# A change to a kernel

A Trainium2 kernel in raw Bass. Each change is traced through the code before it is run; then its result is given, and at the end why.

## The inputs

From the reference program:

~~~python
D_MODEL = 1024
BATCH = 1
SEQ = 256
DEPTH = 2
GRID_W = 64
CTX_LEN = 256
EPS = 1e-6
N_MOD = 9
DN_HEADS = 4
DN_HEAD_DIM = 128
DN_WIDTH = DN_HEADS * DN_HEAD_DIM
CONV_WIDTH = 3
DN_CHUNK = 64
DIFF_HEADS = 4
DIFF_QK_DIM = 64
DIFF_V_DIM = 2 * DIFF_QK_DIM
DIFF_WIDTH = DIFF_HEADS * DIFF_V_DIM
Q_BLOCK = 128
ROPE_BASE = 10000.0
RET_HEADS = 8
RET_KEY_DIM = D_MODEL // RET_HEADS
RET_VALUE_DIM = 2 * RET_KEY_DIM
RET_V_WIDTH = RET_HEADS * RET_VALUE_DIM
RET_CHUNK = 64
D_FF = 2816
N_AB_LAYERS = (DEPTH + 1) // 2
N_RET_LAYERS = DEPTH // 2
AB_SIZES = [DN_WIDTH] * 4 + [2 * DN_HEADS] * 2 + [DIFF_WIDTH] * 3
AB_IN = sum(AB_SIZES)
RET_SIZES = [RET_HEADS * RET_KEY_DIM] * 2 + [RET_V_WIDTH] * 2
RET_IN = sum(RET_SIZES)
kernel_name = "hybrid_deltanet_diffattn_retention_macaron_dit"
F32 = jnp.float32
~~~

The reference program's inputs, by name, type and shape:

~~~text
x: float32 [1, 256, 1024]
c: float32 [1, 1024]
ctx: float32 [1, 256, 1024]
c_ctx: float32 [1024]
ada_w: float32 [2, 1024, 9216]
ada_b: float32 [2, 9216]
norm_w: float32 [2, 3, 1024]
final_norm_w: float32 [1024]
ffn_w_in: float32 [2, 2, 1024, 5632]
ffn_w_out: float32 [2, 2, 2816, 1024]
ab_w_in: float32 [1, 1024, 3600]
ab_conv_w: float32 [1, 3, 1536]
dn_A_log: float32 [1, 2, 4]
dn_dt_bias: float32 [1, 2, 4]
dn_norm_w: float32 [1, 128]
diff_lambda: float32 [1, 4, 64]
diff_subln_w: float32 [1, 128]
ab_w_out: float32 [1, 1024, 1024]
ret_w_in: float32 [1, 1024, 6144]
ret_decay_logit: float32 [1, 2, 8]
ret_w_out: float32 [1, 2048, 1024]
~~~

## The kernel

This version passes the check below. Parts that the changes do not touch are left out, as marked.

~~~python
import math
import numpy as np
import concourse.bass as bass
from concourse import mybir
F32 = mybir.dt.float32
F32R = mybir.dt.float32r
BF16 = mybir.dt.bfloat16
ALU = mybir.AluOpType
ACT = mybir.ActivationFunctionType
AX = mybir.AxisListType
P = 128
D = 1024
KD = D // P
SEQ = 256
T = 2 * SEQ
# ... lines 16 to 23 left out
CTX, LAT = slice(0, SEQ), slice(SEQ, T)
NEG = -1.0e30
LEVELS = 7
C_ID, C_ONE, C_TRIF, C_TRIB, C_CUTF, C_CUTB, C_ROTD, C_ROTR = range(8)
# ... lines 28 to 70 left out
        self.sem, self.n, self.i, self.k = sem, 0, 0, 0
    def inc(self, instruction, by=1):
# ... lines 73 to 86 left out
def build(nc, a):
    sems = {}
    def sem(name):
        if name not in sems:
            sems[name] = nc.alloc_semaphore(name)
        return sems[name]
# ... lines 93 to 102 left out
    x, _ = put("x", [P, KD, T])
    h_parts, at_h = put("h_parts", [P, 2, KD, T], F32R)
    h_lo, h_hi = h_parts[:, 0], h_parts[:, 1]
    w_raw = [put(f"w_raw{i}", [P, 2048])[0] for i in range(2)]
    w_hi, w_lo = [None, None], [None, None]
    w_hi[0], at_ring = put("w_hi0", [P, 2048], F32R)
    w_lo[0], _ = put("w_lo0", [P, 2048], F32R)
    w_hi[1], _ = put("w_hi1", [P, 2048], F32R)
    w_lo[1], _ = put("w_lo1", [P, 2048], F32R)
    ada_w, at_ada = put("ada_w", [P, 2, D])
    silu_c, _ = put("silu_c", [P, 2, D])
    ada_product, _ = put("ada_product", [P, D], BF16)
    at_r = cursor[0]
    cursor[0] += 72 * 1024
    sil, at_sil = put("sil", [P, 2, T])
    prod, at_prod = put("prod", [P, 2, T])
    const, _ = put("const", [P, NCONST])
    mcol, _ = put("mcol", [P, 2, NADA])
    mbias, _ = put("mbias", [P, NADA])
    norm_g, _ = put("norm_g", [P, 7, KD])
    mod, _ = put("mod", [P, 6, 3, 2, KD])
    mod_tmp, _ = put("mod_tmp", [P, 2, KD])
    conv_w, _ = put("conv_w", [P, 12, 3])
    vecs, _ = put("vecs", [P, 8])
    gate_in, _ = put("gate_in", [P, 2, 32])
    small, _ = put("small", [P, 512])
    hid_parts, _ = put("hid_parts", [P, 2, FA, T], F32R, at=at_r)
    hid_lo, hid_hi = hid_parts[:, 0], hid_parts[:, 1]
    ada0, _ = put("ada0", [P, KD, D], at=at_r)
    c_cols = small[:, 440:440 + 2 * KD]
    KB = 1024
    dn, _ = put("dn", [P, 4, DNH, T], at=at_r)
    df, _ = put("df", [P, 3 * DFH, T], at=at_r + 32 * KB)
    df_v, _ = put("df_v", [P, NT, DFH, P], at=at_r + 56 * KB)
    df_o, _ = put("df_o", [P, NT, DFH, P], at=at_r + 64 * KB)
    k_tok, _ = put("k_tok", [P, NT, DNH, P], at=at_r + 32 * KB)
    v_tok, _ = put("v_tok", [P, NT, DNH, P], at=at_r + 40 * KB)
    dn_sq, _ = put("dn_sq", [P, 2, DNH, T], at=at_r + 48 * KB)
# ... lines 141 to 143 left out
    for c in range(2):
        s0 = spots[10 * c:10 * c + 10]
# ... lines 146 to 159 left out
    levels, _ = put("levels", [P, LEVELS * P], at=at_r + 64 * KB)
    g_sums, _ = put("g_sums", [P, 3, 32], at=at_r + 68 * KB)
    g_rest, _ = put("g_rest", [P, 2, 32], at=at_r + 68 * KB + 512)
    g_exps, _ = put("g_exps", [P, 2, 32], at=at_r + 69 * KB)
    dn_o, _ = put("dn_o", [P, NT, DNH, P], at=at_r + 16 * KB)
    y_dn, _ = put("y_dn", [P, DNH, T], at=at_r)
    o_sq, _ = put("o_sq", [P, NT * DNH, P], at=at_r + 8 * KB)
    df_sq, _ = put("df_sq", [P, NT * DFH, P], at=at_r)
    y_df, _ = put("y_df", [P, DFH, T], at=at_h + 24 * KB)
    rq, _ = put("rq", [P, RH, SEQ], at=at_r)
    rk, _ = put("rk", [P, RH, T], at=at_r + 8 * KB)
    rv, _ = put("rv", [P, NT, 2 * D], at=at_r + 24 * KB)
    rg, _ = put("rg", [P, 16, SEQ], at=at_r + 56 * KB)
    ry_span, _ = put("ry_span", [P, 4, 16, SEQ], F32R, at=at_r + 8 * KB)
    ry_parts = ry_span[:, 0:4:3]
    ry_lo, ry_hi = ry_span[:, 0], ry_span[:, 3]
    rc, _ = put("rc", [P, 12 * SEQ], at=at_ada)
# ... lines 177 to 180 left out
    r_square, _ = put("r_square", [P, 2 * SEQ], at=at_h + 28 * KB)
    ps = nc.alloc_psum_tensor("ps", [P, 8, 512], F32)
    NRM = 4
    def c_(i):
        return const[:, i * P:(i + 1) * P]
    ident, ones = c_(C_ID), c_(C_ONE)
    def over(ap, n):
        return ap.unsqueeze(1).to_broadcast([P, n, ap.shape[1]])
    def spread(ap, n):
        return ap.unsqueeze(2).to_broadcast([P, ap.shape[1], n])
    runs = []
    def run(name, n, elems, source):
        s0 = sum(r[2] for r in runs)
# ... lines 194 to 206 left out
    run("diff", 6, 2048, tiles("w_ab", 0))
# ... lines 208 to 213 left out
    run("retq", 4, 2048, tiles("w_ret", 0))
    run("retk", 4, 2048, tiles("w_ret", 4))
# ... lines 216 to 219 left out
    R = {r[0]: r for r in runs}
    STEPS = sum(r[2] for r in runs)
    ELEMS = [r[3] for r in runs for _ in range(r[2])]
    def walk(eng, name, body, tallies=(), skip=0, unrolled=False):
        _, s0, n, _, _ = R[name]
# ... lines 225 to 227 left out
        if looped >= 2:
# ... lines 229 to 236 left out
            first = skip + 2 * looped
        else:
            first = skip
# ... lines 240 to 245 left out
    step_done = sem("step_done")
    acc_free = sem("acc_free")
# ... lines 248 to 251 left out
    sq_ready = sem("sq_ready")
    sq_added = sem("sq_added")
    ssq_done = sem("ssq_done")
    root_done = sem("root_done")
    inverse_done = sem("inverse_done")
    rstd_done = sem("rstd_done")
    mod_ready = sem("mod_ready")
# ... lines 259 to 261 left out
    h_lo_done = sem("h_lo_done")
    ada_ready = [sem(f"ada_ready{i}") for i in range(2)]
    ada_dot = sem("ada_dot")
# ... lines 265 to 271 stand in the diff
        for part, nf in (("a", FA), ("b", FB)):
            ups_before[f"up{j}{part}"] = count
            count += nf
    RESIDENT = 9
    ADA_SHIFT = KD
    ADA_START = 2 * KD
    c_loaded, x_loaded = sem("c_loaded"), sem("x_loaded")
    ada0_ready, ada0_done = [sem(f"ada0_ready{k}") for k in range(KD)], sem("ada0_done")
    def sp_program(sp):
# ... lines 281 to 294 left out
        for name, s0, n, elems, source in runs:
# ... lines 296 to 300 left out
            first = 0
            if s0 == 0:
                load(0, 0, 0, wait=False)
                load(1, 1, 1, wait=False)
                first = 2
# ... lines 306 to 313 left out
        for half in range(2):
# ... lines 315 to 319 left out
    def pool_program(pool):
        def tile(t, slot, wait=True):
            if wait:
                pool.wait_ge(ada_dot, 2 * t - 2)
            index = t if isinstance(t, int) and t < ADA_SHIFT else t - ADA_START + ADA_SHIFT
# ... lines 325 to 339 left out
    def split_hi(act, s, slot, elems):
        act.wait_ge(raw_ready[slot], 8 * (s - slot) + 16)
        if not (isinstance(s, int) and s < 2):
            act.wait_ge(step_done, s - 1)
        act.activation(w_hi[slot][:, 0:elems], w_raw[slot][:, 0:elems], ACT.Copy).then_inc(hi_ready, 1)
    def act_up(act, name, cols):
        n = cols.stop - cols.start
        u0 = ups_before[name] - ups_before["up3a"]
        def body(s, slot, r, ahead):
            act.wait_ge(step_done, s + 1)
# ... lines 350 to 352 left out
            else:
                act.activation(sil[:, slot, 0:n], ps[:, 2 * slot, cols], ACT.Silu).then_inc(silu_done, 1)
            if ahead:
                split_hi(act, s + 2, slot, ahead)
            act.wait_ge(acc_free, s + 3)
            if cols == LAT:
                act.activation(sil[:, slot, 0:n], sil[:, slot, 0:n], ACT.Silu).then_inc(silu_done, 1)
# ... lines 360 to 362 left out
        walk(act, name, body, unrolled=cols == LAT)
    def act_plain(act, name):
        def body(s, slot, r, ahead):
            if ahead:
# ... lines 367 to 375 stand in the diff
            if r >= 2:
                act.wait_ge(ssq_done, r - 1)
        elif not (isinstance(r, int) and r < 2):
            act.wait_ge(sq_added, adds_before(norm) + r - 2)
        out = sil[:, 0, 0:n] if norm != "n00" and isinstance(r, int) and r == 0 else prod[:, slot, 0:n]
        act.activation(out, x[:, bass.ds(r, 1), cols].rearrange("p a n -> p (a n)"),
# ... lines 382 to 390 stand in the diff
                split_hi(act, s + 2, slot, ahead)
# ... lines 392 to 397 stand in the diff
        act.activation(norm_columns(norm, t0, 0), ps[:, NRM, t0:NT], ACT.Sqrt, bias=vecs[:, 2:3],
                       scale=scale).then_inc(root_done, 1)
    def act_modulate(act, norm):
        k, base_c = norms.index(norm), chunks_before[norm]
        def one(c, b):
            act.wait_ge(normed, base_c + c + 1)
            if not (isinstance(c, int) and base_c + c < 2):
                act.wait_ge(h_lo_done, base_c + c - 1)
            for st, cols in live(norm):
                last = act.activation(sil[:, b, cols], prod[:, b, cols], ACT.Identity,
                                      bias=mod[:, k, 1, st, bass.ds(c, 1)], scale=mod[:, k, 0, st, bass.ds(c, 1)])
            last.then_inc(shifted, 1)
            act.wait_ge(shifted, base_c + c + 1)
            cols = streams_of(norm)
            act.activation(h_hi[:, bass.ds(c, 1), cols].rearrange("p a n -> p (a n)"), sil[:, b, cols],
                           ACT.Copy).then_inc(h_hi_done, 1)
        one(0, 0)
        one(1, 1)
        with act.Fori(0, (KD - 2) // 2) as i:
            for b in range(2):
                one(2 * i + 2 + b, b)
# ... lines 419 to 421 left out
        return ((1, LAT),) if norm in ("n12", "fin") else ((0, CTX), (1, LAT))
    ALL = slice(0, T)
    def scalar_program(act):
# ... lines 425 to 434 left out
        split_hi(act, 1, 1, ELEMS[1])
        act_modulate(act, "n00")
        act_up(act, "up0a", ALL)
# ... lines 438 to 461 stand in the diff
        act_modulate(act, "n12")
        act_up(act, "up3a", LAT)
        act_plain(act, "down3a")
# ... lines 465 to 468 left out
    def split_lo(dve, s, slot, elems):
        dve.wait_ge(hi_ready, s + 1)
        dve.tensor_tensor(w_lo[slot][:, 0:elems], w_raw[slot][:, 0:elems], w_hi[slot][:, 0:elems].bitcast(F32),
                          ALU.subtract).then_inc(lo_ready, 1)
    def ada_tile(dve, t, slot):
        dve.wait_ge(ada_ready[slot], 8 * ((t if isinstance(t, int) and t < ADA_SHIFT else t - ADA_START + ADA_SHIFT) - slot) + 16)
        for st in range(2):
            if not (isinstance(t, int) and t == 0 and st == 0):
                dve.wait_ge(ada_dot, 2 * t + st)
            dve.scalar_tensor_tensor(out=ada_product[:], in0=ada_w[:, slot, :], scalar=1.0, in1=silu_c[:, st, :],
                                     op0=ALU.mult, op1=ALU.mult, accum_out=mcol[:, st, bass.ds(t, 1)]) \
               .then_inc(ada_dot, 1)
    ada_next = [0]
    def dve_up(dve, name, cols, ada):
        u0, t0 = ups_before[name], ada_next[0]
        n = cols.stop - cols.start
        def body(s, slot, r, ahead):
            if cols == LAT:
                dve.wait_ge(lat_copied, u0 - ups_before["up3a"] + r + 1)
                parts = sil[:, slot, :].rearrange("p (u t) -> p u t", u=2)
                dve.tensor_tensor(parts, ps[:, 2 * slot:2 * slot + 2, LAT], parts, ALU.add).then_inc(acc_free, 1)
# ... lines 490 to 495 left out
            else:
# ... lines 497 to 499 left out
                dve.tensor_tensor(prod[:, slot, 0:n], sil[:, slot, 0:n], ps[:, 2 * slot + 1, cols], ALU.mult) \
                   .then_inc(acc_free, 1)
# ... lines 502 to 504 left out
            dve.tensor_tensor(hid_lo[:, bass.ds(r, 1), cols].rearrange("p a n -> p (a n)"), prod[:, slot, 0:n],
                              hid_hi[:, bass.ds(r, 1), cols].rearrange("p a n -> p (a n)").bitcast(F32),
                              ALU.subtract).then_inc(hidden_lo, 1)
            for q in range(ada):
                ada_tile(dve, t0 + ada * r + q, (t0 + q) % 2)
        walk(dve, name, body, skip=2)
        ada_next[0] += ada * R[name][2]
    def dve_down(dve, name, norm_gate, streams, ada, norm=None):
# ... lines 513 to 524 stand in the diff
                if n and streams is not BOTH:
                    order_v.inc(last)
                    order_v.wait_by(dve)
                last = dve.scalar_tensor_tensor(out=xc, in0=ps[:, 2 * slot, cols],
                                                scalar=mod[:, k, 2, st, bass.ds(r, 1)], in1=xc,
                                                op0=ALU.mult, op1=ALU.add)
# ... lines 531 to 542 stand in the diff
        def bias(m):
            return over(mbias[:, t + m * KD:t + (m + 1) * KD], 2)
        dve.wait_ge(ada_dot, 2 * (t + 3 * KD)) if norm != "n00" else None
        order_v.inc(dve.tensor_tensor(mod_tmp[:], mcol[:, :, t + KD:t + 2 * KD], bias(1), ALU.add))
        order_v.wait_by(dve)
        order_v.inc(dve.scalar_tensor_tensor(out=mod[:, k, 0], in0=mod_tmp[:], scalar=1.0,
                                             in1=over(norm_g[:, k, :], 2), op0=ALU.add, op1=ALU.mult))
        dve.tensor_tensor(mod[:, k, 1], mcol[:, :, t:t + KD], bias(0), ALU.add).then_inc(mod_ready, 1)
        order_v.wait_by(dve)
    def dve_gate(dve, norm):
# ... lines 553 to 556 left out
        order_v.wait_by(dve)
        order_v.inc(dve.tensor_scalar(mod[:, k, 2], mod_tmp[:], 1.0 if k % 3 == 1 else 0.5, None, ALU.mult))
        order_v.wait_by(dve)
    def norm_columns(norm, t0, at):
# ... lines 561 to 571 stand in the diff
        def normalise(c, b):
            if not (isinstance(c, int) and base_c + c < 2):
                dve.wait_ge(shifted, base_c + c - 1)
            dve.tensor_tensor(prod[:, b, cols], flat(x, c), ps[:, NRM, cols], ALU.mult).then_inc(normed, 1)
        def lo_part(c, b):
            dve.wait_ge(h_hi_done, base_c + c + 1)
            dve.tensor_tensor(flat(h_lo, c), sil[:, b, cols], flat(h_hi, c).bitcast(F32), ALU.subtract) \
               .then_inc(h_lo_done, 1)
        normalise(0, 0)
        normalise(1, 1)
        with dve.Fori(0, (KD - 2) // 2) as i:
            for b in range(2):
                lo_part(2 * i + b, b)
                normalise(2 * i + 2 + b, b)
        lo_part(KD - 2, 0)
        lo_part(KD - 1, 1)
        dve.wait_ge(h_lo_done, base_c + KD)
    BOTH = ((0, CTX), (1, LAT))
    ONLY = ((1, LAT),)
    def vector_program(dve):
        dve.memset(vecs[:, 2:3], EPS).then_inc(sem("eps_set"), 1)
        dve.memset(vecs[:, 3:4], 0.0).then_inc(sq_added, 1)
        for slot in range(2):
            dve.memset(sil[:, slot], 0.0).then_inc(acc_free, 1)
# ... lines 596 to 607 left out
        ada_next[0] = ADA_START
        dve.wait_ge(ada_dot, 2 * ADA_START)
        dve_mod(dve, "n00")
        dve_modulate(dve, "n00")
        dve_up(dve, "up0a", ALL, 2)
# ... lines 613 to 646 stand in the diff
        dve_mod(dve, "n12")
        dve_inverse(dve, "n12", 2)
        dve_modulate(dve, "n12")
        dve_gate(dve, "n12")
        dve_up(dve, "up3a", LAT, 0)
        dve_down(dve, "down3a", "n12", ONLY, 0)
# ... lines 653 to 659 stand in the diff
            if c % (KD // 2) == KD // 2 - 1:
                last.then_inc(sem("out_ready"), 1)
    def products(pe, out, slot, off, nk, rhs_hi, rhs_lo, first=True, last=True):
        for k in range(nk):
            hi = w_hi[slot][:, off + k * P:off + (k + 1) * P]
            lo = w_lo[slot][:, off + k * P:off + (k + 1) * P]
            pe.matmul(out, lo, rhs_hi(k), start=first and k == 0, stop=False)
            pe.matmul(out, hi, rhs_lo(k), start=False, stop=False)
            mm = pe.matmul(out, hi, rhs_hi(k), start=False, stop=last and k == nk - 1)
        return mm
    def pe_ready(pe, s):
        pe.wait_ge(lo_ready, s + 1)
        pe.wait_ge(acc_free, s + 1)
    def joint_products(pe, out, slot, off, parts, start, stop):
        pe.matmul(out, w_hi[slot][:, off:off + P], parts, start=start, stop=stop, skip_group_check=True)
        return pe.matmul(out[:, LAT], w_lo[slot][:, off:off + P], parts[:, 1], start=False, stop=stop,
                         skip_group_check=True)
    def pair_products(pe, s, slot, cols, norm=None):
        pe_ready(pe, s)
        for k in range(KD if norm else 0):
            pe.wait_ge(h_lo_done, chunks_before[norm] + k + 1)
            for u in range(2):
                if cols == LAT:
                    mm = joint_products(pe, ps[:, 2 * slot + u, :], slot, u * D + k * P, h_parts[:, :, k, LAT],
                                        k == 0, k == KD - 1)
                else:
                    mm = products(pe, ps[:, 2 * slot + u, cols], slot, u * D + k * P, 1, lambda _: h_hi[:, k, cols],
                                  lambda _: h_lo[:, k, cols], k == 0, k == KD - 1)
        for u in range(0 if norm else 2):
            for k in range(KD if cols == LAT else 0):
                mm = joint_products(pe, ps[:, 2 * slot + u, :], slot, u * D + k * P, h_parts[:, :, k, LAT],
                                    k == 0, k == KD - 1)
            if cols != LAT:
                mm = products(pe, ps[:, 2 * slot + u, cols], slot, u * D, KD,
                              lambda k: h_hi[:, k, cols], lambda k: h_lo[:, k, cols])
# ... lines 695 to 700 stand in the diff
        for t in range(t0, NT):
# ... lines 702 to 710 stand in the diff
            for k in range(nk):
                if up and isinstance(r, int) and r == 0 and k == nk - 1:
                    pe.wait_ge(hidden_lo, up)
                if ready and isinstance(r, int) and r == 0:
                    ready(k)
                whi = w_hi[slot][:, k * P:(k + 1) * P]
                wlo = w_lo[slot][:, k * P:(k + 1) * P]
                if cols == LAT:
                    mm = joint_products(pe, ps[:, 2 * slot, :], slot, k * P, parts(k), k == 0, k == nk - 1)
                    continue
                lo, hi = parts(k)[:, 0], parts(k)[:, 1]
                pe.matmul(ps[:, 2 * slot, cols], wlo, hi, start=k == 0, stop=False)
                pe.matmul(ps[:, 2 * slot, cols], whi, lo, start=False, stop=False)
# ... lines 724 to 736 stand in the diff
                           start=True, stop=True)
        mm.then_inc(rstd_done, 1)
    def pe_ffn(pe, j, cols, of, norm, t0):
        for part, nf in (("a", FA), ("b", FB)):
# ... lines 741 to 744 left out
    def tensor_program(pe):
        pe.wait_ge(x_loaded, 32)
        for r in range(KD):
            pe.wait_ge(sq_ready, r + 1)
            pe_ssq(pe, "n00", r, prod[:, r % 2], 0).then_inc(ssq_done, 1)
        pe.wait_ge(c_silu, 1)
        for k in range(KD):
            pe.wait_ge(ada0_ready[k], 16)
            for n in range(KD):
                mm = pe.matmul(ps[:, 5, 2 * n:2 * n + 2], ada0[:, k, n * P:(n + 1) * P],
                               c_cols[:, 2 * k:2 * k + 2], start=k == 0 and n == 0, stop=k == KD - 1,
                               skip_group_check=True)
# ... lines 757 to 763 stand in the diff
                pe_merge(pe)
# ... lines 765 to 775 stand in the diff
        pe_rstd(pe, "n12", 2)
        pe_ffn(pe, 3, LAT, "n12", "fin", 2)
        pe_rstd(pe, "fin", 2)
# ... lines 779 to 782 left out
    gates, _ = put("gates", [P, 12, 32])
    ab_tok, G_Y, G_ABS, G_EXP, G_S, G_S2, G_POLY, G_OUT = (gates[:, n, :] for n in range(8))
    log_decay, beta, g_tmp = gates[:, 8, :], gates[:, 9, :], gates[:, 10, :]
    ab_raw, _ = put("ab_raw", [P, NT, 16])
    qk_inv = small[:, 460:492].rearrange("p (w t h) -> p w t h", w=2, t=NT)
    qk_root = small[:, 16:48].rearrange("p (w t h) -> p w t h", w=2, t=NT)
    attn_s, _ = put("attn_s", [P, 6])
    attn_n, _ = put("attn_n", [P, 2, 12])
# ... lines 791 to 828 left out
    ATTN = [(h, qt, SEQ if qt < 2 else T) for h in range(DFH) for qt in range(NT)]
    S_DIFF_END = R["conv"][1]
    DV_BANKS = (4, 5, 6, 4)
    def pe_diff(pe):
# ... lines 833 to 841 left out
        for n in range(len(ATTN) + 2):
            if n < len(ATTN):
                h, qt, nk = ATTN[n]
# ... lines 845 to 865 left out
    def pe_turn_probs(pe, n):
        nk = ATTN[n][2]
# ... lines 868 to 873 left out
    def pe_weigh_values(pe, n):
        h, qt, nk = ATTN[n]
# ... lines 876 to 882 left out
    def act_diff(act):
# ... lines 884 to 889 left out
        for n in range(len(ATTN) + 2):
            if n < len(ATTN):
                nk, st = ATTN[n][2], attn_n[:, n % 2]
# ... lines 893 to 895 left out
                for m in range(2):
                    last = act.activation(at_probs[n % 2][:, m, 0:nk], ps[:, 2 * (n % 2) + m, 0:nk], ACT.Exp,
                                          bias=st[:, 2 + m:3 + m], scale=0.125, accum_out=st[:, 4 + m:5 + m])
                last.then_inc(probs_done, 1)
            if 1 <= n <= len(ATTN):
                nk = ATTN[n - 1][2]
# ... lines 902 to 906 left out
            if n >= 2:
                h, qt, nk = ATTN[n - 2]
# ... lines 909 to 921 left out
    def dve_lambda(dve):
        lam = small[:, 64:320]
        for m in range(2):
            last = dve.tensor_tensor(sil[:, 0, m * 64:(m + 1) * 64],
# ... lines 926 to 930 left out
    def dve_diff(dve):
# ... lines 932 to 938 left out
        for n in range(len(ATTN) + 1):
            if n >= 1:
                nk, st, probs, mixed = ATTN[n - 1][2], attn_n[:, (n - 1) % 2], at_probs[(n - 1) % 2], at_mixed[(n - 1) % 2]
# ... lines 942 to 992 left out
    def dve_conv(dve):
        def body(s, slot, r, ahead):
            dve.wait_ge(conv_center, 2 * r + 2)
            for side, (dst, src, tap) in enumerate(((slice(1, SEQ), slice(0, SEQ - 1), 0), (slice(0, SEQ - 1), slice(1, SEQ), 2))):
                for u in range(2):
                    out = prod[:, u, :].rearrange("p (a t) -> p a t", a=2)[:, :, dst]
                    tap_w = conv_w[:, bass.ds(2 * r + u, 1), tap:tap + 1].rearrange("p a b -> p (a b)")
                    last = dve.scalar_tensor_tensor(
# ... lines 1001 to 1146 left out
    def first(s, b):
        return s == 0 and b == 0
# ... lines 1149 to 1155 left out
    iv_pe, iv_act, iv_dve = ([sem(f"dn_{n}{c}") for c in range(2)] for n in ("products", "scalar", "vector"))
    st_pe, st_act, st_dve = ([sem(f"dn_scan_{n}{d}") for d in range(2)] for n in ("products", "scalar", "vector"))
    g_summed, g_read, g_ready, g_grown = (sem(f"dn_g_{n}") for n in ("summed", "read", "ready", "grown"))
# ... lines 1159 to 1263 left out
        before = f"{(2 * s + b - 1) // 2}{(b + 1) % 2}"
# ... lines 1265 to 1351 left out
    def dve_invert(dve, s):
# ... lines 1353 to 1382 left out
        for l in range(1, LEVELS - 1):
            for c in range(2):
# ... lines 1385 to 1391 left out
                part = crossed(nrm[c], l)
                dve.tensor_tensor(part, part, parted(bank(1, c), l), ALU.subtract).then_inc(iv_dve[c], 1)
                inv(dve, iv_pe, INV_PE, c, s, f"T{l}")
                part = crossed(trn[c], l)
# ... lines 1396 to 1410 left out
        for c in range(2):
            inv(dve, iv_pe, INV_PE, c, s, "T6")
            part = crossed(trn[c], LEVELS - 1)
# ... lines 1414 to 1456 left out
    def act_merge(act):
# ... lines 1458 to 1461 left out
        for half in range(2):
# ... lines 1463 to 1466 left out
        act.activation(o_stat[1], o_stat[0], ACT.Sqrt, bias=vecs[:, 2:3], scale=1.0 / P).then_inc(o_rooted, 1)
# ... lines 1468 to 1472 left out
    def dve_merge(dve):
        deltanet_done(dve)
        def split(c):
            dve.wait_ge(y_hi_done, c + 1)
            dve.tensor_tensor(h_lo[:, c, :], y_chunk(c), h_hi[:, c, :].bitcast(F32), ALU.subtract).then_inc(y_lo_done, 1)
        order_v.inc(dve.tensor_tensor(o_stat[2], q_scale, q_scale, ALU.mult))
        for half in range(2):
            hh = slice(8 * half, 8 * half + 8)
            dve.wait_ge(o_squared, half + 1)
# ... lines 1482 to 1490 left out
        for half in range(2):
            hh = slice(8 * half, 8 * half + 8)
            dve.tensor_tensor(o_heads[:, hh], o_heads[:, hh], spread(o_stat[2][:, hh], P), ALU.mult).then_inc(o_scaled, 1)
# ... lines 1494 to 1504 left out
    def pe_merge(pe):
        for t in range(NT):
            pe.wait_ge(o_scaled, t // 2 + 1)
            for h in range(DNH):
                mm = pe.transpose(ps[:, 4 + t, h * P:(h + 1) * P], dn_o[:, t, h, :], ident)
# ... lines 1510 to 1516 stand in the diff
        for r in range(R["diff"][2]):
            diff_body(R["diff"][1] + r, (R["diff"][1] + r) % 2, r)
        pe_ab16(pe)
# ... lines 1520 to 1539 left out
    def dve_ab(dve):
        def body(s, slot, r, ahead):
            dve.wait_ge(step_done, s + 1)
            dve.tensor_copy(df[:, bass.ds(2 * r, 2), :], ps[:, 2 * slot:2 * slot + 2, :]).then_inc(acc_free, 1)
# ... lines 1544 to 1559 left out
    q_copied, gate_copied = sem("ret_q_copied"), sem("ret_gate_copied")
# ... lines 1561 to 1563 left out
    lg, _ = put("lg", [P, 32])
    rs, _ = put("rs", [P, 2, 6])
    r_staged, r_exps, r_decayed = sem("ret_staged"), sem("ret_exps"), sem("ret_decayed")
    r_scores, r_weighed, r_mixed = sem("ret_scores"), sem("ret_weighed"), sem("ret_mixed")
    r_squared, r_rooted, r_inverse, r_scaled = (sem(f"ret_{n}") for n in ("squared", "rooted", "inverse", "scaled"))
    r_turned, r_gated, r_hi, r_lo = (sem(f"ret_{n}") for n in ("turned", "gated", "hi", "lo"))
# ... lines 1570 to 1585 left out
    def pool_retention(pool):
# ... lines 1587 to 1589 left out
        pool.wait_ge(step_done, S_RG + 8)
# ... lines 1591 to 1595 left out
    def pe_rotate(pe, s, slot, r):
        pe.wait_ge(acc_free, s + 3)
        pe.matmul(ps[:, 5 + slot, :], c_(C_ROTR), sil[:, slot, :], start=True, stop=True).then_inc(rrot, 1)
    def pe_ret(pe):
# ... lines 1600 to 1610 stand in the diff
            pe.wait_ge(acc_free, s + 3)
            if not (isinstance(r, int) and r == 0):
                pe.wait_ge(v_placed, r)
            else:
# ... lines 1615 to 1622 left out
        pe.wait_ge(acc_free, S_RG + 8 + 2)
        def body(h, b, has):
# ... lines 1625 to 1643 left out
            if has(-1):
                pe.wait_ge(r_scaled, h)
                for f in range(2):
                    for qt in range(2):
                        mm = pe.transpose(ps[:, 7 - b, f * 256 + qt * P:f * 256 + (qt + 1) * P],
                                          prod[:, 1 - b, qt * 256 + f * P:qt * 256 + (f + 1) * P], ident)
                mm.then_inc(r_turned, 1)
        head_slots(pe, body)
# ... lines 1652 to 1657 stand in the diff
            split_hi(act, s + 2, slot, ahead)
        walk(act, "retq", q_body)
        act_plain(act, "retk")
        act_softplus(act, 16, 2)
# ... lines 1662 to 1672 left out
        def g_body(s, slot, r, ahead):
            act.wait_ge(step_done, s + 1)
# ... lines 1675 to 1678 left out
            act.wait_ge(acc_free, s + 3)
# ... lines 1680 to 1684 left out
        def body(h, b, has):
            if has(1):
# ... lines 1687 to 1691 left out
                act.activation(back[:, 512:1024], rc[:, 0:512], ACT.Exp, scale=lb).then_inc(r_exps, 1)
                act.activation(dec[:, 0:512], rc[:, 1536:2048], ACT.Exp, scale=lf)
                act.activation(back[:, 0:512], rc[:, 2048:2560], ACT.Exp, scale=lb).then_inc(r_exps, 1)
# ... lines 1695 to 1711 left out
    def dve_ret(dve):
# ... lines 1713 to 1723 left out
        for name, out, total in (("retq", q_out, 0), ("retk", k_out, 4)):
            s0, n = R[name][1], R[name][2]
# ... lines 1726 to 1866 left out
~~~

## The check

Each version is built for the chip and then run in the instruction-level simulator with its race detector on. The run must end, and the outputs must be finite and agree with the reference within bounds. A version can fail by a data race, a semaphore race, a deadlock, NaN or inf, wrong values, a read of memory that it has not written, or a refusal by the build. The simulator fills memory that was never written with NaN and refuses most reads of bytes that still belong to an earlier tile.

## Change 1, to the kernel above

~~~diff
--- before.py
+++ after.py
@@ -265,7 +265,24 @@
     loaded = sem("loaded")
     c_silu = sem("c_silu")
     norms = ["n00", "n01", "n02", "n10", "n11", "n12", "fin"]
-    chunks_before = {n: KD * i for i, n in enumerate(norms)}
+    TAIL = KD - 2
+    SEAMS = {"n01": (CTX, LAT), "n02": (CTX, LAT), "n10": (CTX, LAT), "n11": (LAT, CTX)}
+    whole = [n for n in norms if n not in SEAMS]
+    chunks_before = {n: KD * i for i, n in enumerate(whole)}
+    seam_before = {n: i for i, n in enumerate(SEAMS)}
+    squares_before, count = {}, 0
+    for n in norms:
+        squares_before[n] = count
+        count += TAIL if n in SEAMS else KD
+    seam_made, seam_placed, seam_squared = sem("seam_made"), sem("seam_placed"), sem("seam_squared")
+    seam_summed, seam_rooted, seam_inverse, seam_spread = (sem(f"seam_{n}") for n in ("summed", "rooted", "inverse", "spread"))
+    seam_scaled, seam_hi, seam_lo = sem("seam_scaled"), sem("seam_hi"), sem("seam_lo")
+    def seam_count(norm, half, per):
+        return (2 * seam_before[norm] + half) * per
+    def stream(cols):
+        return 0 if cols == CTX else 1
+    def token_tiles(cols):
+        return range(cols.start // P, cols.stop // P)
     ups_before = {}
     count = 0
     for j in range(4):
@@ -367,9 +384,9 @@
                 split_hi(act, s + 2, slot, ahead)
         walk(act, name, body)
     def adds_before(norm):
-        return 1 + (KD - 2) * (norms.index(norm) - 1)
+        return 1 + sum(TAIL - 1 if n in SEAMS else KD - 2 for n in norms[1:norms.index(norm)])
     def sums_before(norm):
-        return 0 if norm == "n00" else KD + norms.index(norm) - 1
+        return 0 if norm == "n00" else KD + whole.index(norm) - 1
     def act_square(act, norm, r, slot, cols):
         n = cols.stop - cols.start
         if norm == "n00":
@@ -382,9 +399,14 @@
                        ACT.Square).then_inc(sq_ready, 1)
     warm_root, _ = put("warm_root", [P, 1])
     warmed = sem("warmed")
+    SEAM = (NRM, NRM + 1)
     def act_down_norm(act, name, norm, cols):
         s0 = R[name][1]
         def body(s, slot, r, ahead):
+            if norm in SEAMS and isinstance(r, int) and r >= TAIL:
+                if r == TAIL:
+                    act_seam(act, norm, s0 + TAIL)
+                return
             if isinstance(r, int) and r == KD - 1:
                 act.activation(warm_root[:], vecs[:, 2:3], ACT.Sqrt).then_inc(warmed, 1)
             if ahead:
@@ -392,6 +414,46 @@
             act.wait_ge(acc_free, s + 3)
             act_square(act, norm, r, slot, cols)
         walk(act, name, body, skip=2)
+    def scaled_part(c, cols):
+        return (prod[:, 0, cols], prod[:, 1, cols], sil[:, 1, cols], sil[:, 0, cols])[c % 4]
+    def act_seam(act, norm, s6):
+        k = norms.index(norm)
+        done = seam_count(norm, 0, 1)
+        def square(half, i):
+            cols = SEAMS[norm][half]
+            if half == 0:
+                act.wait_ge(seam_placed, done + i + 1)
+            else:
+                act.wait_ge(acc_free, s6 + i + 3)
+            act.activation(prod[:, (s6 + i) % 2, cols], x[:, TAIL + i, cols], ACT.Square).then_inc(seam_squared, 1)
+        def root(half):
+            t = token_tiles(SEAMS[norm][half])
+            act.wait_ge(seam_summed, done + half + 1)
+            act.activation(norm_columns(norm, 0, 0)[:, t.start:t.stop], ps[:, SEAM[half], t.start:t.stop], ACT.Sqrt,
+                           bias=vecs[:, 2:3], scale=1.0 / D).then_inc(seam_rooted, 1)
+        def shift(half, c):
+            cols = SEAMS[norm][half]
+            act.wait_ge(seam_scaled, seam_count(norm, half, KD) + c + 1)
+            act.activation(h_hi[:, c, cols], scaled_part(c, cols), ACT.Identity,
+                           bias=mod[:, k, 1, stream(cols), c:c + 1]).then_inc(seam_hi, 1)
+        act.activation(warm_root[:], vecs[:, 2:3], ACT.Sqrt).then_inc(warmed, 1)
+        for i in range(2):
+            act.wait_ge(sq_added, adds_before(norm) + TAIL - 2 + i)
+            square(0, i)
+        root(0)
+        split_hi(act, s6 + 2, s6 % 2, ELEMS[s6 + 2])
+        for c in range(4):
+            shift(0, c)
+        square(1, 0)
+        shift(0, 4)
+        shift(0, 5)
+        square(1, 1)
+        shift(0, 6)
+        shift(0, 7)
+        split_hi(act, s6 + 3, (s6 + 1) % 2, ELEMS[s6 + 3])
+        root(1)
+        for c in range(KD):
+            shift(1, c)
     def act_root(act, norm, t0, scale):
         k = norms.index(norm)
         act.wait_ge(ssq_done, sums_before(norm) + (KD if norm == "n00" else 1))
@@ -438,24 +500,16 @@
         act_plain(act, "down0a")
         act_up(act, "up0b", ALL)
         act_down_norm(act, "down0b", "n01", ALL)
-        act_root(act, "n01", 0, 1.0 / D)
-        act_modulate(act, "n01")
         act_ab(act)
         act_down_norm(act, "about", "n02", ALL)
-        act_root(act, "n02", 0, 1.0 / D)
-        act_modulate(act, "n02")
         act_up(act, "up1a", ALL)
         act_plain(act, "down1a")
         act_up(act, "up1b", ALL)
         act_down_norm(act, "down1b", "n10", ALL)
-        act_root(act, "n10", 0, 1.0 / D)
-        act_modulate(act, "n10")
         act_up(act, "up2a", ALL)
         act_plain(act, "down2a")
         act_up(act, "up2b", ALL)
         act_down_norm(act, "down2b", "n11", ALL)
-        act_root(act, "n11", 0, 1.0 / D)
-        act_modulate(act, "n11")
         act_ret(act)
         act_down_norm(act, "retout", "n12", LAT)
         act_root(act, "n12", 2, 1.0 / D)
@@ -513,12 +567,17 @@
         k, t0 = norms.index(norm_gate), ada_next[0]
         total = streams[-1][1].stop - streams[0][1].start
         def body(s, slot, r, ahead):
-            if norm and not (isinstance(r, int) and r < 2):
-                dve.wait_ge(sq_ready, chunks_before[norm] + r)
+            if norm and not (isinstance(r, int) and (r < 2 or norm in SEAMS and r > TAIL)):
+                dve.wait_ge(sq_ready, squares_before[norm] + r)
                 dve.wait_ge(sq_added, adds_before(norm) + r - 2)
                 dve.tensor_tensor(sil[:, 0, 0:total], sil[:, 0, 0:total], prod[:, 1 - slot, 0:total], ALU.add) \
                    .then_inc(sq_added, 1)
-            dve.wait_ge(step_done, s + 1)
+            if not (norm in SEAMS and isinstance(r, int) and r >= TAIL):
+                dve.wait_ge(step_done, s + 1)
+            if norm in SEAMS and isinstance(r, int) and r >= TAIL:
+                if r == TAIL:
+                    dve_seam(dve, norm, k, s)
+                return
             parts = streams if streams is BOTH else ((1, CTX), (1, LAT))
             for n, (st, cols) in enumerate(parts):
                 xc = x[:, bass.ds(r, 1), cols if streams is BOTH else LAT].rearrange("p a n -> p (a n)")
@@ -531,12 +590,76 @@
             last.then_inc(acc_free, 1)
             if ahead:
                 split_lo(dve, s + 2, slot, ahead)
-            if ada and not (ada == 2 and isinstance(r, int) and r == KD - 1):
+            if ada:
                 ada_tile(dve, t0 + r, (t0 + slot + R[name][1]) % 2)
         walk(dve, name, body, skip=2 if norm else 0, tallies=() if streams is BOTH else ((order_v, 2),))
         ada_next[0] += R[name][2] if ada else 0
-    def dve_left_tile(dve):
-        ada_tile(dve, ada_next[0] - 1, (ada_next[0] - 1) % 2)
+    def dve_left_tiles(dve):
+        for t in (ada_next[0] - 2, ada_next[0] - 1):
+            ada_tile(dve, t, t % 2)
+    def dve_seam(dve, norm, gate, s6):
+        k = norms.index(norm)
+        done = seam_count(norm, 0, 1)
+        def place(half, i):
+            cols = SEAMS[norm][half]
+            xc = x[:, TAIL + i, cols]
+            op = dve.scalar_tensor_tensor(out=xc, in0=ps[:, 2 * ((s6 + i) % 2) + half, cols],
+                                          scalar=mod[:, gate, 2, stream(cols), TAIL + i:TAIL + i + 1], in1=xc,
+                                          op0=ALU.mult, op1=ALU.add)
+            op.then_inc(acc_free if half else seam_placed, 1)
+        def inverse(half):
+            t = token_tiles(SEAMS[norm][half])
+            dve.wait_ge(seam_rooted, done + half + 1)
+            dve.reciprocal(norm_columns(norm, 0, 8)[:, t.start:t.stop], norm_columns(norm, 0, 0)[:, t.start:t.stop]) \
+               .then_inc(seam_inverse, 1)
+        def scale(half, c):
+            cols = SEAMS[norm][half]
+            if c == 0:
+                dve.wait_ge(seam_spread, done + half + 1)
+                if half == 0:
+                    dve.wait_ge(seam_placed, done + 2)
+                else:
+                    dve.wait_ge(acc_free, s6 + 4)
+            if c >= 4:
+                dve.wait_ge(seam_lo, seam_count(norm, half, KD) + c - 3)
+            dve.scalar_tensor_tensor(out=scaled_part(c, cols), in0=x[:, c, cols],
+                                     scalar=mod[:, k, 0, stream(cols), c:c + 1], in1=ps[:, SEAM[half], cols],
+                                     op0=ALU.mult, op1=ALU.mult).then_inc(seam_scaled, 1)
+        def low(half, c):
+            cols = SEAMS[norm][half]
+            dve.wait_ge(seam_hi, seam_count(norm, half, KD) + c + 1)
+            dve.scalar_tensor_tensor(out=h_lo[:, c, cols], in0=scaled_part(c, cols),
+                                     scalar=mod[:, k, 1, stream(cols), c:c + 1], in1=h_hi[:, c, cols].bitcast(F32),
+                                     op0=ALU.add, op1=ALU.subtract).then_inc(seam_lo, 1)
+        for i in range(2):
+            dve.wait_ge(seam_made, seam_count(norm, 0, 1) + i + 1)
+            place(0, i)
+        dve.wait_ge(mod_ready, k + 1)
+        inverse(0)
+        scale(0, 0)
+        scale(0, 1)
+        dve.wait_ge(step_done, s6 + 1)
+        place(1, 0)
+        scale(0, 2)
+        scale(0, 3)
+        split_lo(dve, s6 + 2, s6 % 2, ELEMS[s6 + 2])
+        for c in range(4):
+            low(0, c)
+            scale(0, c + 4)
+            if c == 0:
+                dve.wait_ge(step_done, s6 + 2)
+                place(1, 1)
+        for c in range(4, KD):
+            low(0, c)
+        split_lo(dve, s6 + 3, (s6 + 1) % 2, ELEMS[s6 + 3])
+        inverse(1)
+        for c in range(4):
+            scale(1, c)
+        for c in range(4):
+            low(1, c)
+            scale(1, c + 4)
+        for c in range(4, KD):
+            low(1, c)
     def dve_mod(dve, norm):
         k = norms.index(norm)
         t = 3 * KD * k
@@ -561,11 +684,11 @@
         first = 320 + 16 * norms.index(norm) + at
         return small[:, first + t0:first + NT]
     def dve_inverse(dve, norm, t0):
-        dve.wait_ge(root_done, norms.index(norm) + 1)
+        dve.wait_ge(root_done, whole.index(norm) + 1)
         dve.reciprocal(norm_columns(norm, t0, 8), norm_columns(norm, t0, 0)).then_inc(inverse_done, 1)
     def dve_modulate(dve, norm):
         base_c, cols = chunks_before[norm], streams_of(norm)
-        dve.wait_ge(rstd_done, norms.index(norm) + 1)
+        dve.wait_ge(rstd_done, whole.index(norm) + 1)
         dve.wait_ge(mod_ready, norms.index(norm) + 1)
         def flat(ap, c):
             return ap[:, bass.ds(c, 1), cols].rearrange("p a n -> p (a n)")
@@ -613,34 +736,26 @@
         dve_gate(dve, "n00")
         dve_down(dve, "down0a", "n00", BOTH, 1)
         dve_up(dve, "up0b", ALL, 2)
+        dve_mod(dve, "n01")
         dve_down(dve, "down0b", "n00", BOTH, 2, norm="n01")
-        dve_mod(dve, "n01")
-        dve_inverse(dve, "n01", 0)
-        dve_modulate(dve, "n01")
-        dve_left_tile(dve)
+        dve_left_tiles(dve)
         dve_ab(dve)
         dve_gate(dve, "n01")
+        dve_mod(dve, "n02")
         dve_down(dve, "about", "n01", BOTH, 0, norm="n02")
-        dve_mod(dve, "n02")
-        dve_inverse(dve, "n02", 0)
-        dve_modulate(dve, "n02")
         dve_gate(dve, "n02")
         dve_up(dve, "up1a", ALL, 2)
         dve_down(dve, "down1a", "n02", BOTH, 1)
         dve_up(dve, "up1b", ALL, 2)
+        dve_mod(dve, "n10")
         dve_down(dve, "down1b", "n02", BOTH, 2, norm="n10")
-        dve_mod(dve, "n10")
-        dve_inverse(dve, "n10", 0)
-        dve_modulate(dve, "n10")
-        dve_left_tile(dve)
+        dve_left_tiles(dve)
         dve_gate(dve, "n10")
         dve_up(dve, "up2a", ALL, 0)
         dve_down(dve, "down2a", "n10", BOTH, 1)
         dve_up(dve, "up2b", ALL, 0)
+        dve_mod(dve, "n11")
         dve_down(dve, "down2b", "n10", BOTH, 0, norm="n11")
-        dve_mod(dve, "n11")
-        dve_inverse(dve, "n11", 0)
-        dve_modulate(dve, "n11")
         dve_ret(dve)
         dve_gate(dve, "n11")
         dve_down(dve, "retout", "n11", ONLY, 0, norm="n12")
@@ -653,7 +768,7 @@
         dve_up(dve, "up3b", LAT, 0)
         dve_down(dve, "down3b", "n12", ONLY, 0, norm="fin")
         dve_inverse(dve, "fin", 2)
-        dve.wait_ge(rstd_done, len(norms))
+        dve.wait_ge(rstd_done, len(whole))
         for c in range(KD):
             last = dve.scalar_tensor_tensor(out=x[:, c, LAT], in0=x[:, c, LAT], scalar=norm_g[:, 6, c:c + 1],
                                             in1=ps[:, NRM, LAT], op0=ALU.mult, op1=ALU.mult)
@@ -695,6 +810,10 @@
         mm.then_inc(step_done, 1)
     def pe_pairs(pe, name, cols, norm=None):
         def body(s, slot, r, ahead):
+            if norm in SEAMS and isinstance(r, int) and r < 2:
+                if r == 0:
+                    pe_seam_pairs(pe, name, norm, s - 2)
+                return
             pair_products(pe, s, slot, cols, norm if isinstance(r, int) and r == 0 else None)
         walk(pe, name, body, skip=2)
     def pe_ssq(pe, norm, r, squares, t0):
@@ -702,9 +821,79 @@
             mm = pe.matmul(ps[:, NRM, t:t + 1], squares[:, (t - t0) * P:(t - t0 + 1) * P], ones[:, 0:1],
                            start=r == 0 and t == t0, stop=r == KD - 1, skip_group_check=True)
         return mm
+    def pe_seam_sum(pe, norm, half, s6, part):
+        cols, bank = SEAMS[norm][half], SEAM[half]
+        if part == 0:
+            pe.wait_ge(sq_added, adds_before(norm) + TAIL - 1)
+        pe.wait_ge(seam_squared, 4 * seam_before[norm] + 2 * half + part + 1)
+        operands = (sil[:, 0], prod[:, s6 % 2]) if part == 0 else (prod[:, (s6 + 1) % 2],)
+        for n, squares in enumerate(operands):
+            for t in token_tiles(cols):
+                mm = pe.matmul(ps[:, bank, t:t + 1], squares[:, t * P:(t + 1) * P], ones[:, 0:1],
+                               start=part == 0 and n == 0 and t == cols.start // P, stop=part == 1, skip_group_check=True)
+        if part == 1:
+            mm.then_inc(seam_summed, 1)
+    def pe_seam_spread(pe, norm, half):
+        cols, inverse = SEAMS[norm][half], norm_columns(norm, 0, 8)
+        pe.wait_ge(seam_inverse, seam_count(norm, half, 1) + 1)
+        for t in token_tiles(cols):
+            mm = pe.matmul(ps[:, SEAM[half], t * P:(t + 1) * P], inverse[:, t:t + 1].to_broadcast([P, P]), ident,
+                           start=True, stop=True)
+        mm.then_inc(seam_spread, 1)
+    def pe_seam_pairs(pe, name, norm, s6):
+        s0 = R[name][1]
+        for half, cols in enumerate(SEAMS[norm]):
+            for r in range(2):
+                slot = (s0 + r) % 2
+                if half == 0:
+                    pe_ready(pe, s0 + r)
+                for k in range(KD):
+                    if r == 0:
+                        pe.wait_ge(seam_lo, seam_count(norm, half, KD) + k + 1)
+                    for u in range(2):
+                        mm = products(pe, ps[:, 2 * slot + u, cols], slot, u * D + k * P, 1, lambda _: h_hi[:, k, cols],
+                                      lambda _: h_lo[:, k, cols], k == 0, k == KD - 1)
+                    if half == 0:
+                        pe_seam_second(pe, norm, s6, KD * r + k)
+                if half == 1:
+                    mm.then_inc(step_done, 1)
+    def pe_seam_second(pe, norm, s6, n):
+        if n == 0:
+            pe_seam_sum(pe, norm, 1, s6, 0)
+        elif n == 2:
+            pe_seam_sum(pe, norm, 1, s6, 1)
+        elif n == KD - 1:
+            pe_seam_spread(pe, norm, 1)
     def pe_down(pe, name, nk, parts, cols, norm=None, up=None, t0=0, ready=None):
         s0 = R[name][1]
+        def half_chunk(i, half, between=lambda k: None):
+            slot, cols = (s0 + TAIL + i) % 2, SEAMS[norm][half]
+            for k in range(nk):
+                lo, hi = (parts(k)[:, n, cols] for n in range(2))
+                whi = w_hi[slot][:, k * P:(k + 1) * P]
+                wlo = w_lo[slot][:, k * P:(k + 1) * P]
+                pe.matmul(ps[:, 2 * slot + half, cols], wlo, hi, start=k == 0, stop=False)
+                pe.matmul(ps[:, 2 * slot + half, cols], whi, lo, start=False, stop=False)
+                mm = pe.matmul(ps[:, 2 * slot + half, cols], whi, hi, start=False, stop=k == nk - 1)
+                between(k)
+            return mm
+        def tail(pe):
+            s6 = s0 + TAIL
+            for i in range(2):
+                pe_ready(pe, s6 + i)
+                half_chunk(i, 0).then_inc(seam_made, 1)
+            pe_seam_sum(pe, norm, 0, s6, 0)
+            def first(k):
+                if k == 3:
+                    pe_seam_sum(pe, norm, 0, s6, 1)
+            half_chunk(0, 1, first).then_inc(step_done, 1)
+            pe_seam_spread(pe, norm, 0)
+            half_chunk(1, 1).then_inc(step_done, 1)
         def body(s, slot, r, ahead):
+            if norm in SEAMS and isinstance(r, int) and r >= TAIL:
+                if r == TAIL:
+                    tail(pe)
+                return
             pe_ready(pe, s)
             if up and isinstance(r, int) and r == 0:
                 pe.wait_ge(hidden_lo, up - 1)
@@ -724,13 +913,13 @@
                 mm = pe.matmul(ps[:, 2 * slot, cols], whi, hi, start=False, stop=k == nk - 1)
             mm.then_inc(step_done, 1)
         walk(pe, name, body, skip=2)
-        if norm:
+        if norm and norm not in SEAMS:
             pe.wait_ge(sq_added, adds_before(norm) + KD - 2)
             pe_ssq(pe, norm, 0, sil[:, 0], t0)
-            pe.wait_ge(sq_ready, chunks_before[norm] + KD)
+            pe.wait_ge(sq_ready, squares_before[norm] + KD)
             pe_ssq(pe, norm, KD - 1, prod[:, (s0 + KD - 1) % 2], t0).then_inc(ssq_done, 1)
     def pe_rstd(pe, norm, t0):
-        pe.wait_ge(inverse_done, norms.index(norm) + 1)
+        pe.wait_ge(inverse_done, whole.index(norm) + 1)
         inverse = norm_columns(norm, 0, 8)
         for t in range(t0, NT):
             mm = pe.matmul(ps[:, NRM, t * P:(t + 1) * P], inverse[:, t:t + 1].to_broadcast([P, P]), ident,
@@ -757,7 +946,6 @@
         mm.then_inc(ada0_done, 1)
         pe_rstd(pe, "n00", 0)
         pe_ffn(pe, 0, ALL, "n00", "n01", 0)
-        pe_rstd(pe, "n01", 0)
         pe_ab(pe)
         def about_ready(k):
             if k == DFH:
@@ -765,11 +953,8 @@
             pe.wait_ge(y_lo_done, k + 1)
         pe_down(pe, "about", KD, lambda k: h_parts[:, :, k, :], ALL, norm="n02",
                 ready=about_ready)
-        pe_rstd(pe, "n02", 0)
         pe_ffn(pe, 1, ALL, "n02", "n10", 0)
-        pe_rstd(pe, "n10", 0)
         pe_ffn(pe, 2, ALL, "n10", "n11", 0)
-        pe_rstd(pe, "n11", 0)
         pe_ret(pe)
         pe_down(pe, "retout", 16, lambda k: ry_parts[:, :, k, :], LAT, norm="n12", t0=2,
                 ready=lambda k: pe.wait_ge(r_lo, k // 2 + 1))
@@ -1510,7 +1695,10 @@
             mm.then_inc(o_turned, 1)
     def pe_ab(pe):
         def diff_body(s, slot, r):
-            pair_products(pe, s, slot, ALL, "n01" if r == 0 else None)
+            if r == 0:
+                pe_seam_pairs(pe, "diff", "n01", s - 2)
+            if r >= 2:
+                pair_products(pe, s, slot, ALL)
             if r >= 4:
                 pe_rotate_diff(pe, 2 * r - 8)
                 pe_rotate_diff(pe, 2 * r - 7)
@@ -1600,11 +1788,26 @@
         def lagged(name, cols, follow):
             s0, n = R[name][1], R[name][2]
             def body(s, slot, r, ahead):
-                pair_products(pe, s, slot, cols, "n11" if name == "retq" and isinstance(r, int) and r == 0 else None)
+                if name == "retq" and isinstance(r, int) and r < 2:
+                    seam_queries(s, slot, r)
+                else:
+                    if name == "retk" and isinstance(r, int) and r == 0:
+                        pe.wait_ge(seam_lo, seam_count("n11", 2, KD))
+                    pair_products(pe, s, slot, cols)
                 if not (isinstance(r, int) and r == 0):
                     follow(s - 1, 1 - slot, r - 1)
             walk(pe, name, body, skip=2)
             follow(s0 + n - 1, (s0 + n - 1) % 2, n - 1)
+        def seam_queries(s, slot, r):
+            pe_ready(pe, s)
+            for k in range(KD):
+                if r == 0:
+                    pe.wait_ge(seam_lo, seam_count("n11", 0, KD) + k + 1)
+                for u in range(2):
+                    mm = joint_products(pe, ps[:, 2 * slot + u, :], slot, u * D + k * P, h_parts[:, :, k, LAT],
+                                        k == 0, k == KD - 1)
+                pe_seam_second(pe, "n11", R["retq"][1] - 2, KD * r + k)
+            mm.then_inc(step_done, 1)
         lagged("retq", LAT, lambda s, slot, r: pe_rotate(pe, s, slot, r))
         lagged("retk", ALL, lambda s, slot, r: pe_rotate(pe, s, slot, r))
         def turn_v(s, slot, r):
@@ -1652,6 +1855,8 @@
     def act_ret(act):
         def q_body(s, slot, r, ahead):
             act.wait_ge(step_done, s + 1)
+            if r == 0:
+                act.wait_ge(seam_lo, seam_count("n11", 2, KD))
             if r >= 2:
                 act.wait_ge(rroped, r - 1)
             act.activation(sil2[slot], ps[:, 2 * slot:2 * slot + 2, CTX], ACT.Copy).then_inc(q_copied, 1)
~~~

### Trace

1. Hunks in order.
- Setup: TAIL=6, SEAMS, `whole`, `squares_before`, ten `seam_*` semaphores; `chunks_before` now holds only n00:0, n12:8, fin:16.
- `adds_before`, `sums_before`: new counts.
- ACT: `act_seam` replaces the last two square steps, root and modulate for n01, n02, n10, n11.
- DVE: `dve_seam`, `dve_left_tiles`, `dve_mod` moved before the down run.
- PE: `half_chunk` uses banks 2*slot and 2*slot+1; sums and spreads use banks 4 and 5; `pe_seam_pairs` and `seam_queries` start the next run.
- `diff`, `retq`, `retk` openings altered; `q_body` gains a wait.

2. Counters of the whole norms. `sq_ready` gets 8 from n00 and 6 from each seam norm, so n12 starts at 8+24=32, which `squares_before["n12"]` gives. `sq_added`: the memset gives 1, and each seam norm adds at r=2..6, five times, which is TAIL-1; n12 starts at 21. `ssq_done`: n12 waits 8+1=9 and fin waits 10. `root_done`, `inverse_done` and `rstd_done` come only from the three norms in `whole`, and fin waits for 3. `h_lo_done` for n12 runs from 8. `mod_ready` still counts every `dve_mod`, so the full index k+1 is right.

3. Moved `dve_mod`. n01 has t=24 and waits `ada_dot` 96. Tiles done before down0b: 16+2*22+8=68, so 136 dots. n02 needs 144; after down0b and its two left tiles 76 tiles are done, 152 dots. n10 needs 192 and 128 tiles are done. n11 needs 240 and all 144 tiles are done. No wait there depends on a later tile. The seam returns before ada tiles r=6 and 7, and `dve_left_tiles` takes exactly `ada_next-2` and `ada_next-1`, with slot t%2.

4. Is r an integer at 6? The loop lines of `walk` are left out. The looped case sets `first = skip + 2 * looped`, and the passing body tested r == KD-1 as an integer. With skip 2, pairs 2..5 looped and 6, 7 unrolled fits, but the unseen line decides.

5. Tail on PE, with s6=s0+6. `pe_ready(s6)` and `pe_ready(s6+1)` need `acc_free` s6+1 and s6+2, given by bodies 4 and 5. Half 0 goes to bank 2*slot, half 1 to 2*slot+1, and `place` reads `2 * ((s6 + i) % 2) + half`. Each bank has one group, so `start` clears nobody else's bits. `place(0,i)` reads one bank while PE writes another. `place(1,i)` raises `acc_free` to s6+3 and s6+4.

6. Sums. After five adds `sil[:,0]` holds squares 0..5. ACT overwrites `prod[s6%2]` after `sq_added` base+4 (square 4 consumed) and the other slot after base+5. `seam_squared` is 1,2 for half 0 and 3,4 for half 1; PE waits `2 * half + part + 1`. Only the first matmul of part 0 has `start`; the Trainium skill's PSUM page says that later columns with clear bits are overwritten and then accumulate. Part 1 then adds to both columns. The spread has complete groups and waits for `seam_inverse`, which follows ACT's read of the sum.

7. Deadlock in half 0? PE: both half-0 chunks, sum part 0, part 1 at k=3, step_done s6+1, spread 0. ACT has both squares from `seam_placed`, then the root. DVE has inverse 0, scales 0 and 1, `place(1,0)` on s6+1, scales 2 and 3. ACT's `split_hi(s6+2)` waits `step_done` s6+1, already reached; DVE's split follows. PE's half_chunk(1,1) gives s6+2, which DVE awaits only after low(0,0) and scale(0,4). ACT needs `acc_free` s6+4 after shift 5; `place(1,1)` comes before scale(0,5). No cycle appears.

8. Half 1. PE's pair r=0 needs `lo_ready` s6+3 and `acc_free` s6+3. At n=0 it awaits square 3, after shift 3 on ACT; at n=2 square 4, after shift 5. ACT then has shifts 6 and 7, `split_hi(s6+3)` on step_done s6+2, and root 1. DVE finishes low(0,7) and `split_lo` before inverse 1, and PE spreads at n=7. Half-1 pairs wait on each `seam_lo`. The order closes.

9. Four rotating buffers. scale(0,4) overwrites `prod[0]` after `seam_lo` base+1, and low(0,0) itself waited `seam_hi`, so ACT has read it. Half 0 touches only its columns; the running sum and second squares sit in the other columns. scale(1,0) waits `seam_spread`, after PE read those squares, and `acc_free` s6+4, so both chunks of x are in. The read-back of `scaled_part` by `low` passes through ACT's `seam_hi`, which waited `seam_scaled`; the same-engine read is therefore covered.

10. "about" reads `h_parts` itself. Could `shift(0,c)` spoil its operand? The spread follows both half-0 chunks; the remaining chunks read `parts(k)[:, n, cols]` with LAT, while ACT and DVE write CTX. LAT writes follow spread 1, issued after half_chunk(1,1). Disjoint until done.

11. Removed waits: DVE's final `h_lo_done` wait. Who next writes sil or prod? For up runs and diff, `step_done` s0+1 comes after PE awaited all eight half-1 `seam_lo`. For retq the step finishes with half 0 only, so ACT could overwrite `sil2` early; the new wait is (6+2)*8=64, all of n11. `retk` r=0 has the same 64 before reading CTX columns.

12. Bank 5 at retq. `pe_rotate` may write bank 5 (`5 + slot`) while `scale(1,c)` reads it. It first waits `acc_free` s0+3, the release of retq's first step. The printed `acc_free` increments are DVE's, and the page on ScalarE and VectorE queues gives strict FIFO; retq's handling sits behind the whole seam, so the reads precede it. The diff rotation starts only at r=4; its body is left out. The merge's banks 4..7 are emptied before `y_lo_done`.

13. Pair groups: half 1's `start` in a bank clears bits of finished half-0 columns but keeps data. In `seam_queries` one joint group covers the bank. `seam_second` gets n=0,2,7 once each, in r=0.

14. Arithmetic and operands: scale is x*scale*rstd; ACT adds bias into `h_hi`; `low` computes (scaled+bias)-hi. The DVE operations have at most one PSUM input. `norm_columns` slices give tiles 2,3 for LAT and 0,1 for CTX. `mod[:,k,1]` reaches ACT through DVE's `mod_ready` wait and `seam_scaled`. No SBUF is added; the total of semaphores cannot be formed from the printed lines, and ten are added.

15. No fault followed through. The riskiest access is ACT's write of `sil2` in retq against `low(1,c)`, closed by `act.wait_ge(seam_lo, seam_count("n11", 2, KD))`. The remaining doubt is the unseen `walk` lines and the semaphore total. The forecast is a pass.

Verdict before the run: it passes the check (chance of passing: 83 in 100).

### Result

The version passed the check. It also gave the right result on a Trainium2 chip.

## Why change 1 passed

A near version failed with a data race:

~~~text
RaceCondition: Single-core race (core 0)
WRITE(sil_60) without proper synchronization with prior op READ(sil_60) which is DVE instruction #1222, but this WRITE is only synchronized with DVE instructions through #1219.
[cut]
~~~

From that version to this one:

~~~diff
--- before.py
+++ after.py
@@ -1856,4 +1856,6 @@
         def q_body(s, slot, r, ahead):
             act.wait_ge(step_done, s + 1)
+            if r == 0:
+                act.wait_ge(seam_lo, seam_count("n11", 2, KD))
             if r >= 2:
                 act.wait_ge(rroped, r - 1)
~~~

The weakest place is the start of `retq`. Its first step finishes on the LAT half alone, because `seam_queries` waits for `seam_count("n11", 0, KD) + k + 1`, at most 56, while DVE may still be in `low(1, c)` on CTX. `scaled_part` puts c = 2, 3, 6, 7 in `sil`, and `q_body` then writes `sil2[slot]`, whose layout is not printed.

ACT's own seam ends with `shift(1, 7)`, which waited for `scale(1, 7)`. That is the last DVE work ACT is known to have seen. `low(1, 4)` to `low(1, 7)` follow it on DVE, and `act.wait_ge(step_done, s + 1)` in `q_body` does not cover them. The added wait for `seam_count("n11", 2, KD)` = (6 + 2) * 8 = 64 covers all of them.

The near version differs only by this wait. Its message names a write of `sil_60` against the read by DVE #1222, with order known only through #1219. If #1219 is `scale(1, 7)` and ids run one per operation, #1222 is `low(1, 6)`, which reads `sil[:, 1]`. That pair, and ACT's `q_body` as the writer, is likely; the message names neither.

The rule comes from code and message: a buffer that another engine reads may be rewritten only after a wait that covers that engine's last reader. The chip result is reported for this version; the near version on a chip is not run.

The trace in hindsight. Step 11 decided it: it saw that `retq`'s first step covers half 0 only and that 64 is the whole of n11. Step 15 named the same access, and the near run agrees with it.

One step is false. Step 7 says `split_hi(s6+2)` finds step_done s6+1 "already reached". ACT's `root(0)` needs only `seam_summed`, raised at k = 3, while the increment follows k = nk - 1, which is 7 in "about". The wait may therefore be pending, harmlessly, since PE reaches it without ACT.

Step 4 rested on the left-out `walk` lines, step 12 on the left-out merge and diff-rotation lines, and step 14 on an unseen semaphore total. The pass settles these for this build.

To carry over. When a change lets a consumer's first step complete on one half of the data, check each buffer the next stage overwrites against the other half's last reader on every engine, and find a wait that covers that reader rather than its predecessor.
